# A change to a kernel

A Trainium2 kernel in raw Bass. Each change is traced through the code before it is run; then its result is given, and at the end why.

## The inputs

From the reference program:

~~~python
D_MODEL = 2048
BATCH = 1
SEQ = 256
DEPTH = 1
DEC_BATCH = 8
DEC_SEQ = 8
PAST_LEN = 1024
PAGE_SIZE = 128
N_HEADS = 16
HEAD_DIM = 64
KV_HEADS = 4
NSA_WIDTH = N_HEADS * HEAD_DIM
KV_WIDTH = KV_HEADS * HEAD_DIM
ROT_DIM = HEAD_DIM // 4
ROPE_THETA = 500000.0
L_CMP = 32
STRIDE = 16
CMP_R = L_CMP // STRIDE
CMP_HIDDEN = 128
L_SEL = 64
SEL_RATIO = L_SEL // STRIDE
SEL_INNER = (L_SEL - L_CMP) // STRIDE + 1
TOP_N = 16
WINDOW = 512
WIN_QB = 128
SEL_QB = 32
SGU_WIDTH = D_MODEL // 2
SGU_GROUPS = 8
SGU_GROUP_DIM = SGU_WIDTH // SGU_GROUPS
CHUNK = 128
MIX_WIDTH = NSA_WIDTH + SGU_WIDTH
IN_COLS = NSA_WIDTH + 6 * KV_WIDTH + 3 * N_HEADS + 2 * SGU_WIDTH
N_MEM = 256
MEM_HEADS = 4
MEM_HEAD_DIM = 128
MEM_WIDTH = MEM_HEADS * MEM_HEAD_DIM
N_GROUPS = 4
EXPERTS_PER_GROUP = 4
N_EXPERTS = N_GROUPS * EXPERTS_PER_GROUP
TOP_K_IN_GROUP = 2
EXPERT_FF = 512
EPS = 1e-6
NEG_INF = -1e30
BIG = 1e9
kernel_name = 'nsa_gmlp_hybrid_step'
~~~

The reference program's inputs, by name, type and shape:

~~~text
x_prompt: float32 [1, 256, 2048]
x_sample: float32 [8, 8, 2048]
cache_cmp_k: float32 [1, 80, 128, 4, 64]
cache_cmp_v: float32 [1, 80, 128, 4, 64]
cache_sel_k: float32 [1, 80, 128, 4, 64]
cache_sel_v: float32 [1, 80, 128, 4, 64]
cache_win_k: float32 [1, 8, 512, 4, 64]
cache_win_v: float32 [1, 8, 512, 4, 64]
cache_mem_k: float32 [1, 8, 256, 4, 128]
cache_mem_v: float32 [1, 8, 256, 4, 128]
page_table: int32 [8, 8]
mem_prompt: float32 [1, 256, 2048]
w_in: float32 [1, 2048, 4656]
g_attn_norm: float32 [1, 2048]
pe_cmp_k: float32 [1, 32, 64]
w_cmp_k1: float32 [1, 2048, 128]
w_cmp_k2: float32 [1, 128, 64]
pe_cmp_v: float32 [1, 32, 64]
w_cmp_v1: float32 [1, 2048, 128]
w_cmp_v2: float32 [1, 128, 64]
g_sgu_v: float32 [1, 1024]
w_sgu: float32 [1, 8, 128, 128]
b_sgu: float32 [1, 8, 128]
g_nsa_out: float32 [1, 1024]
g_sgu_out: float32 [1, 1024]
w_out: float32 [1, 2048, 2048]
g_mem_norm: float32 [1, 2048]
g_mem_src: float32 [1, 2048]
w_mem_q: float32 [1, 2048, 512]
w_mem_k: float32 [1, 2048, 512]
w_mem_v: float32 [1, 2048, 512]
w_mem_o: float32 [1, 512, 2048]
g_moe_norm: float32 [1, 2048]
w_router_group: float32 [1, 2048, 4]
w_router_expert: float32 [1, 2048, 16]
w_exp_gate: float32 [1, 16, 2048, 512]
w_exp_up: float32 [1, 16, 2048, 512]
w_exp_down: float32 [1, 16, 512, 2048]
g_final: float32 [2048]
~~~

## The kernel

This version passes the check below. Parts that the changes do not touch are left out, as marked.

~~~python
from contextlib import ExitStack, contextmanager
import concourse.bass as bass
import numpy as np
from concourse import mybir
F32 = mybir.dt.float32
I32 = mybir.dt.int32
ALU = mybir.AluOpType
ACT = mybir.ActivationFunctionType
AX = mybir.AxisListType.X
D = 2048
P = 128
KC = D // P
SEQ = 256
NB = 8
NT = 8
NS = NB * NT
# ... lines 17 to 19 left out
NH = 16
HD = 64
NG = 4
NJ = NH // NG
KVW = NG * HD
ROT = 16
STRIDE = 16
CH = 128
# ... lines 28 to 30 left out
NCP = NSUBP - 1
STRIDE_ROWS = PAGE // STRIDE
LSEL = 64
NBLK = PAST // LSEL
WIN = 512
SW = 1024
SG = 8
IN_COLS = 4656
NMEM = 256
MH = 4
MD = 128
MW = MH * MD
NE = 16
FF = 512
EPS = 1e-6
# ... lines 46 to 53 stand in the diff
    p = np.arange(P)
    rows = np.zeros((TILES, P))
    rows[0], rows[1] = p, P + p
    rows[2] = PAST + p % NT
    freqs = np.float32(500000.0) ** (-np.arange(ROT // 2, dtype=np.float32) / np.float32(ROT // 2))
    ang = rows.astype(np.float32)[:, :, None] * freqs[None, None, :].astype(np.float32)
# ... lines 60 to 85 left out
        "first": np.tile(4.0 - np.arange(4), (P, 1)),
        "tile_over": np.tile(np.array([-1.0, NS, 2 * NS, 3 * NS, 4 * NS]), (P, 1)),
        "before": np.tile((np.arange(NE)[None, :] < np.arange(NE)[:, None]).reshape(1, -1) * 1.0, (P, 1)),
# ... lines 89 to 105 left out
        self.sem, self.n, self.turn, self.eng = sem, 0, 0, None
    def on(self, eng):
        self.eng = eng
        return self
    def link(self, ins):
        self.n += 1
        ins.then_inc(self.sem, 1)
        self.eng.wait_ge(self.sem, self.turn + self.n)
    @contextmanager
    def loop(self, i, turns, per):
        start, self.turn = self.n, i * per
        yield
        assert self.n - start == per, self.n - start
        self.n, self.turn = start + turns * per, 0
def trunk(nc, A, out, scratch, const_at):
    top = ExitStack()
    with top:
        def sb(scope, name, shape, dt=F32):
            return scope.enter_context(nc.sbuf_tensor(name, shape, dt))
        kept_sems, phase_sems = [], []
        def sem(name, keep=False):
            handle = nc.alloc_semaphore(name=name)
            (kept_sems if keep else phase_sems).append(handle)
            return handle
# ... lines 130 to 133 left out
        bank2 = [top.enter_context(nc.psum_tensor(f"bank2_{i}", [P, 1024], F32)) for i in range(4)]
        bank = [bank2[i // 2][:, 512 * (i % 2):512 * (i % 2) + 512] for i in range(8)]
# ... lines 136 to 143 left out
        ident = cst("ident")
        gain_attn = sb(top, "gain_attn", [P, KC])
# ... lines 146 to 149 left out
        mem_kT = sb(top, "mem_kT", [P, MH, NMEM])
        mem_kv = sb(top, "mem_kv", [P, 2, 2 * MW])
        window_out = sem("window_out", True)
# ... lines 153 to 155 left out
            def _(sp):
                sp.dma_start(const[:, :], A["const"]).then_inc(const_loaded, 16)
                for dst, src in ((gain_attn, "g_attn_norm"), (gain_src, "g_mem_src"), (gain_mem, "g_mem_norm"),
                                 (gain_moe, "g_moe_norm")):
                    sp.dma_start(dst[:, :], A[src][0].rearrange("(p c) -> p c", c=KC)).then_inc(const_loaded, 16)
                sp.dma_start(gain_mix[0:64, :], A["g_nsa_out"][0].rearrange("(p c) -> p c", c=KC)).then_inc(const_loaded, 16)
                sp.dma_start(gain_mix[64:128, :], A["g_sgu_out"][0].rearrange("(p c) -> p c", c=KC)).then_inc(const_loaded, 16)
                sp.wait_ge(const_loaded, 16 * 7)
        cmp_rows = sb(top, "cmp_rows", [P, NB // 2], I32)
# ... lines 165 to 170 left out
                def _(sp):
                    sp.dma_start(pages_T[:, :], A["page_table"].rearrange("(i u) n -> (u n) i", u=2), allow_slow_non_contiguous=True).then_inc(pages_in, 16)
                @block.vector
                def _(dve):
                    dve.wait_ge(pages_in, 16)
                    dve.tensor_copy(pages_f[:, :], pages_T[:, :]).then_inc(pages_cast, 1)
                    dve.wait_ge(pages_spread, 1)
                    dve.tensor_scalar(cmp_rows[:, :], bank[7][:, 0:NB // 2], float(STRIDE_ROWS), cst("row_of"), ALU.mult, ALU.add).then_inc(rows_known, 1)
                @block.tensor
                def _(pe):
                    pe.wait_ge(pages_cast, 1)
                    pe.matmul(bank[7][:, 0:NB // 2], cst("page_of")[0:2 * NPG, :], pages_f[:, :], start=True, stop=True).then_inc(pages_spread, 1)
        def norm_transpose(tag, tiles, segs, stores=(), ahead=(), last=()):
# ... lines 184 to 187 left out
            with ExitStack() as scope:
# ... lines 189 to 193 left out
                def _(act):
                    for i, (src, _, _, loaded) in enumerate(tiles):
                        if loaded:
                            act.wait_ge(*loaded)
                        for j, (a, b) in enumerate(segs):
# ... lines 199 to 201 left out
                            act.activation(junk, src[:, a:b], ACT.Square,
                                           accum_out=ms[:, k:k + 1]).then_inc(squared, 1)
                    act.wait_ge(scaled, 1)
                    act.activation(ms[:, :], ms[:, :], ACT.Sqrt).then_inc(rooted, 1)
                @block.vector
                def _(dve):
                    own = dve_steps.on(dve)
                    dve.wait_ge(squared, n * ns)
                    dve.tensor_scalar(ms[:, :], ms[:, :], 1.0 / width, EPS, ALU.mult, ALU.add).then_inc(scaled, 1)
                    dve.wait_ge(rooted, 1)
                    own.link(dve.reciprocal(ms[:, :], ms[:, :]))
                    def normalise(i):
                        if i >= 2:
                            dve.wait_ge(turned, 4 * (i - 1))
                            if stores:
                                dve.wait_ge(stored[i % 2], 16 * (i // 2))
                        for j, (a, b) in enumerate(segs):
                            k = i * ns + j
# ... lines 220 to 230 stand in the diff
                            normalise(i)
                        if i >= 1:
                            drain(i - 1)
                @block.tensor
                def _(pe):
                    for i in range(n):
# ... lines 237 to 239 left out
                        for c in range(KC):
                            mm = pe.transpose(bank[(i % 2) * 4 + c // 4][:, (c % 4) * P:(c % 4) * P + P],
                                              hn[:, i % 2, c:D:KC], ident)
                            if c % 4 == 3:
                                mm.then_inc(turned, 1)
# ... lines 245 to 257 left out
        def transpose_jobs(tag, jobs, loads=(), after=None):
# ... lines 259 to 263 left out
                def _(sp):
                    for dst, src in loads:
                        sp.dma_start(dst, src).then_inc(loaded, 16)
# ... lines 267 to 288 left out
                def _(act):
                    copies(act, act.copy, 0)
                @block.vector
                def _(dve):
                    copies(dve, dve.tensor_copy, 1)
        def project(tag, hT, toks, plan, wbuf, residual=False, chunks=KC, aside=None, first=None, x_loaded=None):
# ... lines 295 to 305 left out
            with nc.Block() as block:
                @block.sync
                def _(sp):
                    def load(u, i, w, width, dst):
                        sp.wait_ge(ready[u], i * toks)
                        sp.dma_start(wbuf[u][:, 0:chunks, 0:width], w).then_inc(loaded[u], 16)
# ... lines 312 to 357 left out
                def _(dve):
                    if x_loaded:
                        dve.wait_ge(*x_loaded)
                    def take(u, i, w, width, dst):
                        for r in range(0, toks) if residual else range(1, toks, 2):
# ... lines 363 to 366 left out
                            if residual:
                                half = width // 2
# ... lines 369 to 374 left out
        with ExitStack() as scope:
            hmT = sb(scope, "hmT", [P, KC, NMEM])
            wbuf = [sb(scope, f"w_mem{u}", [P, KC, 512]) for u in range(2)]
            mem_w_loaded = sem("mem_w_loaded")
            with ExitStack() as inner:
                mem_x = sb(inner, "mem_x", [P, 2, D])
                mem_loaded = sem("mem_loaded")
                with nc.Block() as block:
                    @block.sync
                    def _(sp):
                        sp.dma_start(mem_x[:, :, :], A["mem_prompt"][0].rearrange("(r p) n -> p r n", p=P)).then_inc(mem_loaded, 16)
                norm_transpose("mem_src", [(mem_x[:, r, :], gain_src, hmT[:, :, r * P:(r + 1) * P], (mem_loaded, 16))
                                           for r in range(2)], [(0, D)], ahead=[(wbuf[0][:, :, :], w_view("w_mem_k"), mem_w_loaded)])
            project("mem_kv", hmT, 2, (0, None, [
# ... lines 389 to 400 stand in the diff
                with nc.Block() as block:
                    @block.sync
                    def _(sp):
                        sp.dma_start(x0[0:NS, 2, :], A["x_sample"].rearrange("b t n -> (b t) n")).then_inc(x_loaded, 16)
                        for r in range(2):
                            sp.dma_start(x0[:, r, :], A["x_prompt"][0, r * P:(r + 1) * P, :]).then_inc(x_loaded, 16)
                    @block.vector
                    def _(dve):
                        dve.memset(x0[NS:P, 2, :], 0.0)
# ... lines 410 to 496 stand in the diff
                    own.link(dve.reciprocal(vms[:, :], vms[:, :]))
                    dve.wait_ge(vgain_loaded, 16)
                    for r in range(TILES):
# ... lines 500 to 555 stand in the diff
        vc = sb(attn, "vc", [NCS, NB, KVW])
        vc_p = sb(attn, "vc_p", [NCP, KVW])
        pages = sb(attn, "pages", [1, NB * NPG], I32)
        with ExitStack() as scope:
            rawg = sb(scope, "rawg", [P, 2, STRIDE * KVW // 2])
            subT = sb(scope, "subT", [P, 8, 512])
            w1 = sb(scope, "w1", [P, 2, KC, CH])
            w2k = sb(scope, "w2k", [P, P])
            w2v = sb(scope, "w2v", [P, HD])
            pe_rows = sb(scope, "pe_rows", [KC, 2, P])
            peT = sb(scope, "peT", [P, 2, KC])
            pe_bias = sb(scope, "pe_bias", [P, 2])
            hid = sb(scope, "hid", [P, 504])
            cw_loaded, pe_turned, pe_copied, pe_summed, pe_ready, pages_loaded = (sem(x) for x in (
# ... lines 570 to 580 left out
            with nc.Block() as block:
                @block.sync
                def _(sp):
                    for u, kind in enumerate("kv"):
                        sp.dma_start(w1[:, u, :, :], A[f"w_cmp_{kind}1"][0].rearrange("(m p) h -> p m h", p=P)).then_inc(cw_loaded, 16)
                        sp.dma_start(pe_rows[:, u, :], A[f"pe_cmp_{kind}"][0].rearrange("(m l) d -> m (l d)", m=KC)).then_inc(cw_loaded, 16)
                    for n in range(2):
                        sp.dma_start(w2k[:, HD * n:HD * n + HD], A["w_cmp_k2"][0]).then_inc(cw_loaded, 16)
                    sp.dma_start(w2v[:, :], A["w_cmp_v2"][0]).then_inc(cw_loaded, 16)
                    sp.dma_start(pages[:, :], A["page_table"].rearrange("b n -> (b n)").unsqueeze(0)).then_inc(pages_loaded, 16)
                    for u in range(2):
                        src = out[("cmp_k_p", "cmp_v_p")[u]][0, 0].rearrange("(n s) g d -> n (s g d)", s=STRIDE)
                        for v in range(2):
                            sp.wait_ge(regrouped[v], NB + u - 1)
                        sp.dma_start(raw[0:NSUBP, u, :], src).then_inc(prompt_loaded[u], 16)
                    sp.wait_ge(pages_loaded, 16)
                @block.gpsimd
                def _(pool):
                    for turn in range(2, NB):
                        for v in range(2):
                            pool.wait_ge(regrouped[v], turn - 1)
# ... lines 602 to 618 stand in the diff
                            pe.wait_ge(regrouped[q // 4], turn + 1)
                        if turn * 4 + q // 2 > 1:
                            pe.wait_ge(sub_copied[q % 2], turn * 4 + q // 2 - 1)
                        for g in range(NG):
                            a = g * 512 + (q % 4) * P
                            mm = pe.transpose(bank[q % 4][:, g * n:g * n + n], rawg[0:n, q // 4, a:a + P], ident[0:n, 0:n])
                        mm.then_inc(sub_turned, 1)
                    def hidden(turn, q):
                        n, u = rows_of(turn), turn % 2
                        heads, nk = heads_of(turn)
# ... lines 629 to 632 left out
                        for r in range(2):
                            mm = pe.matmul(bank[4 + u][:, 0:heads * nk], w1[:, u, 8 * r + q, :], x[:, :, r:r + nk],
                                           start=(q == 0 and r == 0), stop=(q == 7 and r == 1))
                        if q == 7:
                            mm.then_inc(hid_summed, 1)
# ... lines 638 to 643 stand in the diff
                            mm = pe.matmul(bank[6][:, 0:heads * nk], w2k[:, :], hid[:, 0:heads * nk], start=True, stop=True)
                        else:
                            for k in range(heads):
                                mm = pe.matmul(bank[7][0:nk, HD * k:HD * k + HD], hid[:, nk * k:nk * k + nk], w2v[:, :],
                                               start=True, stop=True)
# ... lines 649 to 654 stand in the diff
                            if turn + 1 < TURNS:
                                turn_block(turn + 1, q)
# ... lines 657 to 659 left out
                def regroup(eng, copy, v, turn):
                    n, u = rows_of(turn), turn % 2
                    if turn < NB:
                        eng.wait_ge(raw_loaded[u], turn // 2 * 16 + 16)
                    else:
                        eng.wait_ge(prompt_loaded[u], 16)
                    if turn:
                        eng.wait_ge(sub_turned, (turn - 1) * 8 + 4 * v + 4)
                    half = raw[0:n, u, v * 2048:v * 2048 + 2048]
                    copy(rawg[0:n, v, :].rearrange("p (g s d) -> p g s d", g=NG, d=HD),
                         half.rearrange("p (s g d) -> p g s d", g=NG, d=HD)).then_inc(regrouped[v], 1)
# ... lines 671 to 675 left out
                def _(act):
                    regroup(act, act.copy, 0, 0)
                    for turn in range(TURNS + 1):
# ... lines 679 to 686 left out
                        if not turn:
                            act.wait_ge(pe_ready, 1)
                            continue
                        done = turn - 1
                        heads, nk = heads_of(done)
                        act.wait_ge(hid_summed, done + 1)
                        if done:
                            act.wait_ge(kv_made, done)
                        act.activation(hid[:, 0:heads * nk], bank[4 + done % 2][:, 0:heads * nk], ACT.Silu,
                                       bias=pe_bias[:, done % 2:done % 2 + 1]).then_inc(hid_ready, 1)
# ... lines 697 to 706 stand in the diff
                        dve.wait_ge(kv_made, turn + 1)
                        if turn % 2 == 0:
                            n = NCP if prompt else 2 * NCS
                            for h in range(2):
                                rows = slice(64 * h, 64 * h + 64)
                                src = bank[6][rows, 0:NG * n].rearrange("p (c g n) -> p c g n", c=2, g=2)[:, :, h, :]
                                dst = kcT_p[rows, :, :] if prompt else kcT[rows, :, i * n:i * n + n]
                                ins = dve.tensor_copy(dst, src)
                        elif prompt:
                            ins = dve.tensor_copy(vc_p[:, :], bank[7][0:NCP, 0:KVW])
                        else:
                            ins = dve.tensor_copy(vc[:, 2 * i:2 * i + 2, :].rearrange("p b (g d) -> p g b d", g=NG),
                                                  bank[7][0:NCS, :].rearrange("p (g b d) -> p g b d", g=NG, b=2))
                        ins.then_inc(kv_kept, 1)
                    for turn in range(TURNS):
                        for q in (1, 3):
                            copy_block(dve, dve.tensor_copy, turn, q)
                        if turn >= 2:
# ... lines 725 to 730 stand in the diff
                    keep(TURNS - 1)
        end_of_era()
        raw_scope.close()
        gates_ht = sb(attn, "gates_ht", [P, NB, 3])
        qr_bd = sb(attn, "qr_bd", [P, 2, NB, P])
# ... lines 736 to 749 left out
                def _(sp):
                    for h in range(NH):
                        sp.dma_start(gates_ht[h * NT:(h + 1) * NT, :, :],
                                     scratch["gates"][:, 3 * h:3 * h + 3].rearrange("(b t) c -> t b c", b=NB)).then_inc(gates_loaded, 16)
# ... lines 754 to 791 left out
                def _(act):
                    act.wait_ge(cmp_centred, 1)
                    act.activation(pc[:, :, :], sc[:, :, :], ACT.Exp).then_inc(cmp_exp, 1)
# ... lines 795 to 1026 left out
                def _(sp):
                    for b in range(NB):
                        sp.dma_start(scratch["moe_y"][b * NT:b * NT + NT, 0:SW].rearrange("t (h d) -> h t d", d=HD), o_s[:, b, :]).then_inc(o_stored, 16)
                    sp.wait_ge(o_stored, 16 * NB)
                    sp.dma_start(mix[0:NS, 2, 0:SW], scratch["moe_y"][0:NS, 0:SW]).then_inc(o_placed, 16)
                    sp.wait_ge(o_placed, 16)
# ... lines 1033 to 1101 left out
                def _(pool):
                    for n, (r, g, kind) in enumerate(STEPS):
                        if kind == 0:
                            c_mul = cst("cmp_mul", to="p (r k) -> p r k", r=2)[:, r, :].unsqueeze(1).to_broadcast([P, NJ, NCP])
                            pool.wait_ge(exp_c_ready, n // 2 + 1)
                            pool.tensor_tensor(s_c[:, :, :], s_c[:, :, :], c_mul, ALU.mult).then_inc(c_ready, 1)
# ... lines 1108 to 1173 left out
                def _(pool):
                    pool.memset(mix[NS:P, 2, :], 0.0)
# ... lines 1176 to 1216 left out
        wbuf = [sb(w_out_scope, f"w_out{u}", [P, KC, 512]) for u in range(2)]
        with nc.Block() as block:
            @block.sync
            def _(sp):
                sp.dma_start(x[0:NS, 2, :], A["x_sample"].rearrange("b t n -> (b t) n")).then_inc(x_again, 16)
                sp.dma_start(x[:, 0:2, :], A["x_prompt"][0].rearrange("(r p) n -> p r n", p=P)).then_inc(x_again, 16)
                sp.dma_start(wbuf[0][:, :, :], w_view("w_out")[:, :, 0:512]).then_inc(w_out_loaded, 16)
            @block.vector
            def _(dve):
                dve.memset(x[NS:P, 2, :], 0.0)
# ... lines 1227 to 1252 left out
                        def _(pe):
                            pe.wait_ge(wq_loaded, 16)
                            for h in range(MH):
                                for c in range(KC):
                                    mm = pe.matmul(bank[h][:, 0:TILES * P], w_q[:, c, h * MD:(h + 1) * MD], hT[:, c, :],
                                                   start=(c == 0), stop=(c == KC - 1))
                                mm.then_inc(hq_made, 1)
                        @block.vector
                        def _(dve):
                            for h in range(MH):
                                dve.wait_ge(hq_made, h + 1)
                                dve.tensor_copy(hqT[:, h, :], bank[h][:, 0:TILES * P])
# ... lines 1265 to 1332 left out
                    def _(act):
                        for n in range(4):
                            act.wait_ge(max_ready, n + 1)
                            for j in range(PARTS[n]):
                                act.activation(s[:, j, :], s[:, j, :], ACT.Exp, bias=stat[:, 0, j:j + 1],
                                               accum_out=stat[:, 1, j:j + 1]).then_inc(exp_ready, 1)
                            copy_blocks(act, act.copy, 0, n)
# ... lines 1340 to 1393 left out
        with ExitStack() as scope:
# ... lines 1395 to 1401 left out
            PAIRS = 2 * TILES
# ... lines 1403 to 1409 left out
            both = sb(scope, "both", [P, TILES, NE])
            wts = sb(scope, "wts", [P, TILES, 2])
            over = sb(scope, "over", [P, NE, 5])
            tiles = sb(scope, "tiles", [P, NE])
# ... lines 1414 to 1453 left out
                def _(act):
                    act.wait_ge(g_centred, 1)
                    act.activation(eg[:, :, :], eg[:, :, :], ACT.Exp).then_inc(g_exp, 1)
                    act.wait_ge(e_centred, 1)
                    act.activation(m[:, 5, :], m[:, 4, :], ACT.Exp).then_inc(e_exp, 1)
# ... lines 1459 to 1503 left out
                    L(dve.tensor_tensor(prior[:, :, :], cst("before", to="p (e f) -> p e f", e=NE),
                                        tiles[:, :].unsqueeze(1).to_broadcast([P, NE, NE]), ALU.mult))
# ... lines 1506 to 1717 left out
_SCRATCH = {"gates": (NS, 48), "hn": (SEQ + NS, D), "slots": ((3 * NE + 1) * P, 4), "moe_y": (2 * TILES * P, D)}
# ... lines 1719 to 1731 left out
    scratch = {n: nc.dram_tensor(f"scratch_{n}", shape, F32, kind="Internal").ap() for n, shape in _SCRATCH.items()}
# ... lines 1733 to 1735 left out
~~~

## The check

Each version is built for the chip and then run in the instruction-level simulator with its race detector on. The run must end, and the outputs must be finite and agree with the reference within bounds. A version can fail by a data race, a semaphore race, a deadlock, NaN or inf, wrong values, a read of memory that it has not written, or a refusal by the build. The simulator fills memory that was never written with NaN and refuses most reads of bytes that still belong to an earlier tile.

## Change 1, to the kernel above

~~~diff
--- before.py
+++ after.py
@@ -46,8 +46,11 @@
 NEG = -1e30
 SCALE = HD ** -0.5
 MSCALE = MD ** -0.5
-C_Q, C_KC, C_VC, C_KS, C_VS, C_KW, C_VW, C_G, C_U, C_V = 0, 1024, 1280, 1536, 1792, 2048, 2304, 2560, 2608, 3632
+Q_COLS = 1024
+Z_COLS = IN_COLS - Q_COLS
+C_KC, C_VC, C_KS, C_VS, C_KW, C_VW, C_G, C_U, C_V = 0, 256, 512, 768, 1024, 1280, 1536, 1584, 2608
 TILES = 3
+TOK = SEQ + NS
 TURNS_MAX = NE + 2 * (SEQ + NS) // NS
 BLANK = 1 << 20
 def shape_constants():
@@ -220,11 +223,12 @@
                             dve.tensor_scalar(hn[:, i % 2, a:b], tiles[i][0][:, a:b], ms[:, k:k + 1], None,
                                               ALU.mult).then_inc(normed, 1)
                     def drain(i):
+                        rows = tiles[i][2].shape[-1]
                         for j in range(4):
                             dve.wait_ge(turned, 4 * i + j + 1)
                             dve.tensor_tensor(tiles[i][2][:, 4 * j:4 * j + 4, :],
-                                              bank[(i % 2) * 4 + j].rearrange("p (c r) -> p c r", c=4),
-                                              tiles[i][1][:, 4 * j:4 * j + 4].unsqueeze(2).to_broadcast([P, 4, P]),
+                                              bank[(i % 2) * 4 + j].rearrange("p (c r) -> p c r", c=4)[:, :, 0:rows],
+                                              tiles[i][1][:, 4 * j:4 * j + 4].unsqueeze(2).to_broadcast([P, 4, rows]),
                                               ALU.mult).then_inc(drained, 1)
                     for i in range(n + 1):
                         if i < n:
@@ -389,12 +393,23 @@
                 (w_view("w_mem_k"), 512, lambda r: mem_kv[:, r, 0:512]),
                 (w_view("w_mem_v"), 512, lambda r: mem_kv[:, r, 512:1024])]), wbuf, first=mem_w_loaded)
         attn = top.enter_context(ExitStack())
-        Z = sb(attn, "Z", [P, TILES, IN_COLS])
+        raw_scope = top.enter_context(ExitStack())
+        raw = raw_scope.enter_context(nc.sbuf_tensor("raw", [P, 2, STRIDE * KVW], F32, side="right"))
+        raw_loaded = [sem(f"raw_loaded{u}", True) for u in range(2)]
+        def gather_cmp(pool, turn):
+            u, i = turn % 2, turn // 2
+            pool.indirect_dma_start(out=raw[:, u, :], out_offset=None,
+                                    in_=A[("cache_cmp_k", "cache_cmp_v")[u]][0].rearrange("p (n s) g d -> (p n) (s g d)", s=STRIDE),
+                                    in_offset=bass.IndirectOffsetOnAxis(ap=cmp_rows[:, i:i + 1], axis=0)).then_inc(raw_loaded[u], 16)
+        Z = sb(attn, "Z", [P, TILES, Z_COLS])
+        qT = sb(attn, "qT", [P, 8, TOK])
+        qrT = sb(attn, "qrT", [P, 8, TOK])
+        kT = sb(attn, "kT", [P, 4, TOK])
         with ExitStack() as scope:
-            hT = sb(scope, "hT", [P, KC, TILES * P])
-            wbuf = [sb(scope, "w_in0", [P, KC, 512])]
+            hT = sb(scope, "hT", [P, KC, TOK])
             w_in = w_view("w_in")
             w_in_loaded = sem("w_in_loaded")
+            first_w = raw[:, :, :].rearrange("p u (c n) -> p (u c) n", n=512)
             with ExitStack() as inner:
                 x0 = sb(inner, "x0", [P, TILES, D])
                 x_loaded = sem("x_loaded")
@@ -410,87 +425,216 @@
                     @block.gpsimd
                     def _(pool):
                         pool.memset(Z[NS:P, 2, :], 0.0)
-                norm_transpose("attn", [(x0[:, r, :], gain_attn, hT[:, :, r * P:(r + 1) * P], (x_loaded, 48))
+                norm_transpose("attn", [(x0[:, r, :], gain_attn, hT[:, :, r * P:min(r * P + P, TOK)], (x_loaded, 48))
                                         for r in range(TILES)], [(0, D)],
-                               ahead=[(wbuf[0][:, :, :], w_in[:, :, 0:512], w_in_loaded)])
-            wbuf.append(sb(scope, "w_in1", [P, KC, 512]))
-            def shift_windows(act):
-                for cache, dst in (("cache_win_k", "win_k_s"), ("cache_win_v", "win_v_s")):
-                    act.dma_start(out[dst][0, :, 0:WIN - NT].rearrange("b (s t) g d -> b s (t g d)", s=NT),
-                                  A[cache][0, :, NT:WIN].rearrange("b (s t) g d -> b s (t g d)", s=NT)).then_inc(window_out, 16)
-            project("w_in", hT, TILES, (4, lambda i, u: (w_in[:, :, bass.ds(i * 1024 + u * 512, 512)], 512,
-                                                       lambda r: Z[:, r, bass.ds(i * 1024 + u * 512, 512)]), [
-                (w_in[:, :, 4096:4608], 512, lambda r: Z[:, r, 4096:4608]),
-                (w_in[:, :, 4608:IN_COLS], 48, lambda r: Z[:, r, 4608:IN_COLS])]), wbuf, aside=shift_windows, first=w_in_loaded)
-        qT = sb(attn, "qT", [P, 8, TILES * P])
-        qrT = sb(attn, "qrT", [P, 8, TILES * P])
-        kT = sb(attn, "kT", [P, 4, TILES * P])
-        state_out = sem("state_out")
-        raw_scope = top.enter_context(ExitStack())
-        raw = raw_scope.enter_context(nc.sbuf_tensor("raw", [P, 2, STRIDE * KVW], F32, side="right"))
-        raw_loaded = [sem(f"raw_loaded{u}", True) for u in range(2)]
-        def gather_cmp(pool, turn):
-            u, i = turn % 2, turn // 2
-            pool.indirect_dma_start(out=raw[:, u, :], out_offset=None,
-                                    in_=A[("cache_cmp_k", "cache_cmp_v")[u]][0].rearrange("p (n s) g d -> (p n) (s g d)", s=STRIDE),
-                                    in_offset=bass.IndirectOffsetOnAxis(ap=cmp_rows[:, i:i + 1], axis=0)).then_inc(raw_loaded[u], 16)
-        with ExitStack() as scope:
-            QQ = sb(scope, "QQ", [P, TILES, 1024])
-            QR = sb(scope, "QR", [P, TILES, 1024])
+                               ahead=[(first_w, w_in[:, :, 0:512], w_in_loaded)])
+            wbuf = [first_w, sb(scope, "w_in1", [P, KC, 512])]
+            QQ = sb(scope, "QQ", [P, TILES, 512])
+            QR = sb(scope, "QR", [P, TILES, 512])
             vgain = sb(scope, "vgain", [P, SW])
-            with ExitStack() as inner:
-                ta = sb(inner, "rope_a", [P, 256])
-                tb = sb(inner, "rope_b", [P, 256])
-                vjunk = sb(inner, "vjunk", [P, SW])
-                vms = sb(inner, "vms", [P, TILES])
-                q_copied, v_squared, v_scaled, v_rooted = (sem(x) for x in ("q_copied", "v_squared", "v_scaled", "v_rooted"))
-                roped, gated, v_ready, vgain_loaded = (sem(x) for x in ("roped", "gated", "v_ready", "vgain_loaded"))
-                block = inner.enter_context(nc.Block())
+            ta = sb(scope, "rope_a", [P, 128])
+            tb = sb(scope, "rope_b", [P, 128])
+            vjunk = sb(scope, "vjunk", [P, SW])
+            vms = sb(scope, "vms", [P, TILES])
+            loaded = [w_in_loaded, sem("w_in_loaded1")]
+            ready = [sem(f"w_in_ready{u}") for u in range(2)]
+            taken_a, taken_d, roped, turned, v_squared, v_scaled, v_rooted, v_ready, gated, vgain_loaded, state_out, blank_q = (sem("w_in_" + x) for x in (
+                "taken_a", "taken_d", "roped", "turned", "v_squared", "v_scaled", "v_rooted", "v_ready", "gated", "vgain_loaded", "state_out", "blank_q"))
+            copied = [sem(f"w_in_copied{v}") for v in range(2)]
+            GUV = [C_G, C_G + 420, C_G + 840, C_G + 1260, C_G + 1680, Z_COLS]
+            Q0, KS, Q1, KW, KC_, V2, V1, UV, U1, GU = range(10)
+            COLS = {Q0: (0, 512), Q1: (512, 512), KS: (Q_COLS + C_KS, 512), KW: (Q_COLS + C_KW, 512), KC_: (Q_COLS + C_KC, 512)}
+            for n in range(5):
+                COLS[V2 + n] = (Q_COLS + GUV[4 - n], GUV[5 - n] - GUV[4 - n])
+            NT_IN = len(COLS)
+            def tok_rows(r):
+                return P if r < 2 else NS
+            def q_jobs(c):
+                return [([(j, src[0:tok_rows(r), r, P * j:P * j + P]) for j in range(NJ)], tok_rows(r), dst[:, 4 * c:4 * c + 4, r * P:r * P + tok_rows(r)])
+                        for r in range(TILES) for src, dst in ((QQ, qT), (QR, qrT))]
+            k_jobs = [([(n, Z[0:tok_rows(r), r, col:col + P]) for n, col in enumerate((C_KS, C_KS + P, C_KW, C_KW + P))], tok_rows(r),
+                       kT[:, :, r * P:r * P + tok_rows(r)]) for r in range(TILES)]
+            m_jobs = [([(h, mem_kv[:, r, h * MD:(h + 1) * MD]) for h in range(MH)], P, mem_kT[:, :, r * P:(r + 1) * P]) for r in range(2)]
+            JOBS = {KS: m_jobs + q_jobs(0), KW: q_jobs(1), KC_: k_jobs}
+            J_BEFORE = {n: sum(len(JOBS.get(m, ())) for m in range(n)) for n in range(NT_IN + 1)}
+            def copy_jobs(eng, copy, v, n):
+                for k, (_, rows, dst) in enumerate(JOBS.get(n, ()), J_BEFORE[n]):
+                    if k % 2 == v:
+                        eng.wait_ge(turned, k + 1)
+                        copy(dst, bank[3 + 4 * v][:, :].rearrange("p (c r) -> p c r", c=4)[:, :, 0:rows]).then_inc(copied[v], 1)
+            with nc.Block() as block:
+                @block.sync
+                def _(sp):
+                    stored = [0]
+                    def store(dst, src):
+                        stored[0] += 1
+                        sp.dma_start(dst, src).then_inc(state_out, 16)
+                    def state(kind, col):
+                        for r in range(2):
+                            store(out[kind + "_p"][0, 0, r * P:(r + 1) * P].rearrange("r g d -> r (g d)"),
+                                  Z[:, r, col:col + KVW])
+                    def state_s(kind, col):
+                        store(out[kind + "_s"][0].rearrange("b t g d -> (b t) (g d)"),
+                              Z[0:NS, 2, col:col + KVW])
+                    def window(kind, col):
+                        state(kind, col)
+                        for b in range(NB):
+                            store(out[kind + "_s"][0, b, WIN - NT:WIN].rearrange("t g d -> t (g d)"),
+                                  Z[b * NT:(b + 1) * NT, 2, col:col + KVW])
+                    def load(n):
+                        a, width = COLS[n]
+                        if n >= 2:
+                            sp.wait_ge(ready[n % 2], TILES * (n // 2))
+                        sp.dma_start(wbuf[n % 2][:, :, 0:width], w_in[:, :, a:a + width]).then_inc(loaded[n % 2], 16)
+                    load(1)
+                    sp.dma_start(vgain[:, :], A["g_sgu_v"][0].partition_broadcast(P)).then_inc(vgain_loaded, 16)
+                    for n, kind in enumerate(("mem_k_p", "mem_v_p")):
+                        for r in range(2):
+                            store(out[kind][0, 0, r * P:(r + 1) * P].rearrange("r h d -> r (h d)"),
+                                  mem_kv[:, r, n * MW:(n + 1) * MW])
+                    for n in range(2, NT_IN):
+                        load(n)
+                        done = n - 2
+                        if done in (KS, KW, KC_):
+                            sp.wait_ge(taken_a, done + 1)
+                            sp.wait_ge(taken_d, done + 1)
+                            if done != KC_:
+                                sp.wait_ge(roped, done + 1)
+                        if done == KS:
+                            for kind, col in (("sel_k", C_KS), ("sel_v", C_VS)):
+                                state(kind, col)
+                                state_s(kind, col)
+                        if done == KW:
+                            window("win_k", C_KW)
+                            window("win_v", C_VW)
+                        if done == KC_:
+                            for kind, col in (("cmp_k", C_KC), ("cmp_v", C_VC)):
+                                state(kind, col)
+                                state_s(kind, col)
+                    sp.wait_ge(v_ready, TILES)
+                    store(out["sgu_v_s"][0].rearrange("b t n -> (b t) n"), Z[0:NS, 2, C_V:C_V + SW])
+                    sp.wait_ge(gated, 1)
+                    store(scratch["gates"], Z[0:NS, 2, C_G:C_G + 48])
+                    sp.wait_ge(state_out, 16 * stored[0])
                 @block.gpsimd
                 def _(pool):
+                    pool.memset(QQ[NS:P, 2, :], 0.0).then_inc(blank_q, 1)
+                    pool.wait_ge(ready[0], TILES * (NT_IN // 2))
                     for turn in range(2):
                         gather_cmp(pool, turn)
+                @block.tensor
+                def _(pe):
+                    def multiply(n):
+                        u, width = n % 2, COLS[n][1]
+                        half = width // 2
+                        pe.wait_ge(loaded[u], n // 2 * 16 + 16)
+                        if n >= 2:
+                            pe.wait_ge(taken_a, n - 1)
+                            if n - 2 <= KC_:
+                                pe.wait_ge(taken_d, n - 1)
+                        for r in range(TILES):
+                            for c in range(KC):
+                                w = wbuf[u][:, c, 0:width]
+                                if n in (Q0, Q1):
+                                    w = w.rearrange("p (g j d) -> p j g d", g=2, j=NJ)
+                                if r < 2:
+                                    mm = pe.matmul(bank[4 * u + r][:, 0:width], hT[:, c, r * P:(r + 1) * P], w, start=(c == 0), stop=(c == KC - 1))
+                                    continue
+                                for h in range(2):
+                                    part = w[:, 2 * h:2 * h + 2] if n in (Q0, Q1) else w[:, h * half:(h + 1) * half]
+                                    mm = pe.matmul(bank[4 * u + r][64 * h:64 * h + 64, 0:half], hT[:, c, r * P:r * P + NS], part,
+                                                   start=(c == 0), stop=(c == KC - 1))
+                            mm.then_inc(ready[u], 1)
+                    def turn_blocks(n):
+                        for k, (blocks, rows, _) in enumerate(JOBS.get(n, ()), J_BEFORE[n]):
+                            if k == J_BEFORE[n] + (len(m_jobs) if n == KS else 0):
+                                pe.wait_ge(taken_a, n)
+                                pe.wait_ge(roped, n)
+                            if k >= 2:
+                                pe.wait_ge(copied[k % 2], k // 2)
+                            for j, src in blocks:
+                                mm = pe.transpose(bank[3 + 4 * (k % 2)][:, j * P:j * P + rows], src, ident[0:rows, 0:rows])
+                            mm.then_inc(turned, 1)
+                    for n in range(NT_IN):
+                        multiply(n)
+                        turn_blocks(n)
                 @block.scalar
                 def _(act):
                     own = act_steps.on(act)
-                    for r in range(TILES):
-                        for c in range(2):
-                            a = C_Q + 512 * c
-                            for dst in (QR, QQ):
-                                act.copy(dst[:, r, 512 * c:512 * c + 512].rearrange("p (j g d) -> p g j d", j=NJ, g=2),
-                                         Z[:, r, a:a + 512].rearrange("p (g j d) -> p g j d", j=NJ, g=2)).then_inc(q_copied, 1)
-                    own.link(act.activation(Z[:, :, C_U:IN_COLS], Z[:, :, C_U:IN_COLS], ACT.Gelu_apprx_tanh))
-                    for r in range(TILES):
-                        if r:
-                            act.wait_ge(v_squared, r)
-                        act.activation(vjunk[:, :], Z[:, r, C_V:C_V + SW], ACT.Square,
-                                       accum_out=vms[:, r:r + 1]).then_inc(v_squared, 1)
+                    act.wait_ge(blank_q, 1)
+                    act.wait_ge(ready[0], 1)
+                    for cache, dst in (("cache_win_k", "win_k_s"), ("cache_win_v", "win_v_s")):
+                        act.dma_start(out[dst][0, :, 0:WIN - NT].rearrange("b (s t) g d -> b s (t g d)", s=NT),
+                                      A[cache][0, :, NT:WIN].rearrange("b (s t) g d -> b s (t g d)", s=NT)).then_inc(window_out, 16)
+                    def take(n):
+                        u, (a, width) = n % 2, COLS[n]
+                        z, half = a - Q_COLS, width // 2
+                        for r in (0, 2) if n in (KS, KW, KC_) else range(TILES):
+                            act.wait_ge(ready[u], TILES * (n // 2) + r + 1)
+                            src = bank[4 * u + r]
+                            if n == Q1 and r == 0:
+                                act.wait_ge(turned, J_BEFORE[KS + 1])
+                                act.wait_ge(taken_d, KS + 1)
+                            if n in (Q0, Q1):
+                                dst = QQ[:, r, :]
+                            else:
+                                dst = Z[:, r, z:z + width]
+                            pieces = [(dst, src[:, 0:width])] if r < 2 else [(dst[0:NS, 0:half], src[0:NS, 0:half]), (dst[0:NS, half:width], src[NS:P, 0:half])]
+                            for to, of in pieces:
+                                ins = act.activation(to, of, ACT.Gelu_apprx_tanh) if n > KC_ and n != GU else act.copy(to, of)
+                        ins.then_inc(taken_a, 1)
+                    for n in range(NT_IN):
+                        take(n)
+                        if n == UV:
+                            act.wait_ge(taken_a, n + 1)
+                            for r in range(TILES):
+                                if r:
+                                    act.wait_ge(v_squared, r)
+                                act.activation(vjunk[:, :], Z[:, r, C_V:C_V + SW], ACT.Square,
+                                               accum_out=vms[:, r:r + 1]).then_inc(v_squared, 1)
+                            act.wait_ge(v_scaled, 1)
+                            act.activation(vms[:, :], vms[:, :], ACT.Sqrt).then_inc(v_rooted, 1)
+                        copy_jobs(act, act.copy, 0, n)
+                    act.wait_ge(taken_a, NT_IN)
+                    act.activation(Z[:, :, C_U:GUV[1]], Z[:, :, C_U:GUV[1]], ACT.Gelu_apprx_tanh)
                     act.activation(Z[:, :, C_G:C_G + 48], Z[:, :, C_G:C_G + 48], ACT.Sigmoid).then_inc(gated, 1)
-                    act.wait_ge(v_scaled, 1)
-                    act.activation(vms[:, :], vms[:, :], ACT.Sqrt).then_inc(v_rooted, 1)
                 @block.vector
                 def _(dve):
                     own = dve_steps.on(dve)
                     cos2 = cst("cos2", to="p (r n) -> p r n", r=TILES)
                     sin2 = cst("sin2", to="p (r n) -> p r n", r=TILES)
-                    def rope(x, r, n, like):
-                        def over(v):
-                            while len(v.shape) < len(x.shape):
-                                v = v.unsqueeze(1)
-                            return v.to_broadcast(list(x.shape[:-1]) + [v.shape[-1]])
-                        a, b = like(ta[:, 0:n * ROT]), like(tb[:, 0:n * ROT])
-                        dve.tensor_tensor(a, x, over(cos2[:, r, :]), ALU.mult)
-                        ix = tuple([slice(None)] * (len(x.shape) - 1))
-                        dve.tensor_tensor(b[ix + (slice(0, 8),)], x[ix + (slice(8, 16),)], over(sin2[:, r, 0:8]), ALU.mult)
-                        own.link(dve.tensor_tensor(b[ix + (slice(8, 16),)], x[ix + (slice(0, 8),)], over(sin2[:, r, 8:16]), ALU.mult))
+                    def rope(x, r, heads):
+                        a, b = (t[:, 0:heads * ROT].rearrange("p (h d) -> p h d", d=ROT) for t in (ta, tb))
+                        over = lambda v, k: v.unsqueeze(1).to_broadcast([P, heads, k])
+                        dve.tensor_tensor(a, x, over(cos2[:, r, :], ROT), ALU.mult)
+                        dve.tensor_tensor(b[:, :, 0:8], x[:, :, 8:16], over(sin2[:, r, 0:8], 8), ALU.mult)
+                        own.link(dve.tensor_tensor(b[:, :, 8:16], x[:, :, 0:8], over(sin2[:, r, 8:16], 8), ALU.mult))
                         own.link(dve.tensor_tensor(x, a, b, ALU.add))
-                    dve.wait_ge(q_copied, 4 * TILES)
-                    for r in range(TILES):
-                        rope(QR[:, r, :].rearrange("p (h d) -> p h d", d=HD)[:, :, 0:ROT], r, NH,
-                             lambda v: v.rearrange("p (h d) -> p h d", d=ROT))
-                        rope(Z[:, r, C_KS:C_KS + 1024].rearrange("p (k h d) -> p k h d", k=2, d=HD)[:, :, 0:NG, 0:ROT], r, 2 * NG,
-                             lambda v: v.rearrange("p (k h d) -> p k h d", k=2, d=ROT))
-                    dve.sem_inc(roped, 1)
+                    def take(n):
+                        u, (a, width) = n % 2, COLS[n]
+                        z = a - Q_COLS
+                        if n in (Q0, Q1):
+                            if n == Q1:
+                                dve.wait_ge(turned, J_BEFORE[KS + 1])
+                            dve.wait_ge(taken_a, n + 1)
+                            dve.tensor_copy(QR[:, :, :], QQ[:, :, :]).then_inc(taken_d, 1)
+                            dve.wait_ge(taken_d, n + 1)
+                            for r in range(TILES):
+                                rope(QR[:, r, :].rearrange("p (h d) -> p h d", d=HD)[:, :, 0:ROT], r, 2 * NJ)
+                        else:
+                            dve.wait_ge(ready[u], TILES * (n // 2) + 2)
+                            dve.tensor_copy(Z[:, 1, z:z + width], bank[4 * u + 1][:, 0:width]).then_inc(taken_d, 1)
+                            if n == KC_:
+                                return
+                            dve.wait_ge(taken_d, n + 1)
+                            dve.wait_ge(taken_a, n + 1)
+                            for r in range(TILES):
+                                rope(Z[:, r, z:z + KVW].rearrange("p (h d) -> p h d", d=HD)[:, :, 0:ROT], r, NG)
+                        dve.sem_inc(roped, 1)
+                    for n in range(NT_IN):
+                        if n <= KC_:
+                            take(n)
+                        copy_jobs(dve, dve.tensor_copy, 1, n)
                     dve.wait_ge(v_squared, TILES)
                     dve.tensor_scalar(vms[:, :], vms[:, :], 1.0 / SW, EPS, ALU.mult, ALU.add).then_inc(v_scaled, 1)
                     dve.wait_ge(v_rooted, 1)
@@ -500,56 +644,8 @@
                         v = Z[:, r, C_V:C_V + SW]
                         dve.scalar_tensor_tensor(out=v, in0=v, scalar=vms[:, r:r + 1], in1=vgain[:, :],
                                                  op0=ALU.mult, op1=ALU.mult).then_inc(v_ready, 1)
-                @block.sync
-                def _(sp):
-                    stored = [0]
-                    def store(dst, src):
-                        stored[0] += 1
-                        sp.dma_start(dst, src).then_inc(state_out, 16)
-                    sp.dma_start(vgain[:, :], A["g_sgu_v"][0].partition_broadcast(P)).then_inc(vgain_loaded, 16)
-                    def state(kind, col):
-                        for r in range(2):
-                            store(out[kind + "_p"][0, 0, r * P:(r + 1) * P].rearrange("r g d -> r (g d)"),
-                                         Z[:, r, col:col + KVW])
-                    def state_s(kind, col):
-                        store(out[kind + "_s"][0].rearrange("b t g d -> (b t) (g d)"),
-                                     Z[0:NS, 2, col:col + KVW])
-                    for kind, col in (("cmp_k", C_KC), ("cmp_v", C_VC), ("sel_v", C_VS)):
-                        state(kind, col)
-                        state_s(kind, col)
-                    state("win_v", C_VW)
-                    for n, kind in enumerate(("mem_k_p", "mem_v_p")):
-                        for r in range(2):
-                            store(out[kind][0, 0, r * P:(r + 1) * P].rearrange("r h d -> r (h d)"),
-                                         mem_kv[:, r, n * MW:(n + 1) * MW])
-                    sp.wait_ge(roped, 1)
-                    state("sel_k", C_KS)
-                    state_s("sel_k", C_KS)
-                    state("win_k", C_KW)
-                    for kind, col in (("win_k_s", C_KW), ("win_v_s", C_VW)):
-                        for b in range(NB):
-                            store(out[kind][0, b, WIN - NT:WIN].rearrange("t g d -> t (g d)"),
-                                         Z[b * NT:(b + 1) * NT, 2, col:col + KVW])
-                    sp.wait_ge(gated, 1)
-                    store(scratch["gates"], Z[0:NS, 2, C_G:C_G + 48])
-                    sp.wait_ge(v_ready, TILES)
-                    store(out["sgu_v_s"][0].rearrange("b t n -> (b t) n"), Z[0:NS, 2, C_V:C_V + SW])
-                    sp.wait_ge(state_out, 16 * stored[0])
             def bank_view(n):
                 return lambda b: b[:, 0:n * P].rearrange("p (c r) -> p c r", c=n)
-            jobs = []
-            for r in range(TILES):
-                rows = slice(r * P, (r + 1) * P)
-                for src, dst in ((QQ, qT), (QR, qrT)):
-                    for c in range(2):
-                        jobs.append(([(P, P, j * P, src[:, r, (4 * c + j) * P:(4 * c + j + 1) * P]) for j in range(NJ)],
-                                     [(dst[:, 4 * c:4 * c + 4, rows], bank_view(4))]))
-                jobs.append(([(P, P, n * P, Z[:, r, col:col + P]) for n, col in enumerate((C_KS, C_KS + P, C_KW, C_KW + P))],
-                             [(kT[:, :, rows], bank_view(4))]))
-            for r in range(2):
-                jobs.append(([(P, P, h * P, mem_kv[:, r, h * MD:(h + 1) * MD]) for h in range(MH)],
-                             [(mem_kT[:, :, r * P:(r + 1) * P], bank_view(4))]))
-            transpose_jobs("qk", jobs)
         end_of_era()
         kcT = sb(attn, "kcT", [P, 2, NB * NCS])
         kcT_p = sb(attn, "kcT_p", [P, 2, NCP])
@@ -602,17 +698,6 @@
                         gather_cmp(pool, turn)
                 @block.tensor
                 def _(pe):
-                    pe.wait_ge(cw_loaded, 16 * 7)
-                    for u in range(2):
-                        mm = pe.transpose(bank[0][:, 16 * u:16 * u + KC], pe_rows[:, u, :], ident[0:KC, 0:KC])
-                    mm.then_inc(pe_turned, 1)
-                    pe.wait_ge(pe_copied, 1)
-                    for u in range(2):
-                        for m in range(KC):
-                            mm = pe.matmul(bank[1][:, u:u + 1], w1[:, u, m, :], peT[:, u, m:m + 1],
-                                           start=(m == 0), stop=(m == KC - 1))
-                    mm.then_inc(pe_summed, 1)
-                    pe.wait_ge(pe_ready, 1)
                     def turn_block(turn, q):
                         n = rows_of(turn)
                         if q % 4 == 0:
@@ -638,6 +723,8 @@
                     def keys_values(turn):
                         heads, nk = heads_of(turn)
                         pe.wait_ge(hid_ready, turn + 1)
+                        if turn == 0:
+                            pe.wait_ge(pe_ready, 1)
                         if turn >= 2:
                             pe.wait_ge(kv_kept, turn - 1)
                         if turn % 2 == 0:
@@ -649,6 +736,16 @@
                         mm.then_inc(kv_made, 1)
                     for q in range(8):
                         turn_block(0, q)
+                    pe.wait_ge(cw_loaded, 16 * 7)
+                    for u in range(2):
+                        mm = pe.transpose(bank[7][:, 16 * u:16 * u + KC], pe_rows[:, u, :], ident[0:KC, 0:KC])
+                    mm.then_inc(pe_turned, 1)
+                    pe.wait_ge(pe_copied, 1)
+                    for u in range(2):
+                        for m in range(KC):
+                            mm = pe.matmul(bank[6][:, u:u + 1], w1[:, u, m, :], peT[:, u, m:m + 1],
+                                           start=(m == 0), stop=(m == KC - 1))
+                    mm.then_inc(pe_summed, 1)
                     for turn in range(TURNS):
                         for q in range(8):
                             hidden(turn, q)
@@ -697,10 +794,11 @@
                 @block.vector
                 def _(dve):
                     regroup(dve, dve.tensor_copy, 1, 0)
-                    dve.wait_ge(pe_turned, 1)
-                    dve.tensor_copy(peT[:, :, :], bank[0][:, 0:32].rearrange("p (u m) -> p u m", u=2)).then_inc(pe_copied, 1)
-                    dve.wait_ge(pe_summed, 1)
-                    dve.tensor_copy(pe_bias[:, :], bank[1][:, 0:2]).then_inc(pe_ready, 1)
+                    def bias():
+                        dve.wait_ge(pe_turned, 1)
+                        dve.tensor_copy(peT[:, :, :], bank[7][:, 0:32].rearrange("p (u m) -> p u m", u=2)).then_inc(pe_copied, 1)
+                        dve.wait_ge(pe_summed, 1)
+                        dve.tensor_copy(pe_bias[:, :], bank[6][:, 0:2]).then_inc(pe_ready, 1)
                     def keep(turn):
                         i = turn // 2
                         prompt = turn >= NB
@@ -725,6 +823,8 @@
                             keep(turn - 2)
                         for q in (5, 7):
                             copy_block(dve, dve.tensor_copy, turn, q)
+                        if turn == 0:
+                            bias()
                         if turn + 1 < TURNS:
                             regroup(dve, dve.tensor_copy, 1, turn + 1)
                     keep(TURNS - 2)
~~~

### Trace

1. Hunks in order.
- Constants: `Z` loses the 1024 q columns (`Z_COLS` = 3632), offsets shift down, `TOK` = 320.
- `drain`: width becomes `rows`, 64 for tile 2.
- Allocation: `raw`, `qT`, `qrT`, `kT` come before the projection; `first_w` views `raw` as `wbuf[0]`.
- Main hunk: one block for ten weight panels `n` = 0..9; matmuls in banks `4u+r`, transposes in banks 3 and 7; semaphores `loaded`, `ready`, `taken_a`, `taken_d`, `roped`, `turned`, `copied`, `blank_q`, `gated`.
- Removal of the old store block and `transpose_jobs("qk")`.
- Compression: the bias work moves from banks 0, 1 to banks 7, 6, after `turn_block(0, q)`; the vector side becomes `bias()`.

2. Shapes and space. `raw` holds 2×4096 floats, that is 16×512, matching `first_w`. `GUV` = 1584, 2004, 2424, 2844, 3264, 3632; widths 368, 420, 420, 420, 420; halves 184, 210. `GU` covers 1584..2004, with 48 gate columns and u from 1632, which the tail activations `C_U:GUV[1]` and `C_G:C_G + 48` handle. v begins at 2608, inside panel `UV` (2424..2844), so v is complete after `take(UV)`. Bytes printed: Z 43584, qT and qrT 20480, kT 5120, raw 32768, hT 20480, w_in1 32768, QQ and QR 12288, vgain and vjunk 8192, ta and tb 1024, mem_kT and mem_kv 12288: 188992, about 185 KiB. The `const` size is left out, so the total cannot be formed.

3. Job numbering. `KS`=1 has 2+6 jobs, `KW`=3 has 6, `KC_`=4 has 3. `J_BEFORE` = 0, 0, 8, 8, 14, 17. `q_jobs` order per r is QQ then QR, so even k reads QQ (copied by ACT from bank 3), odd k reads QR (DVE, bank 7). `pe.wait_ge(copied[k % 2], k // 2)`: k=2 waits copied[0]≥1 (k=0), k=9 waits copied[1]≥4 (k=1,3,5,7), k=16 waits copied[0]≥8. Banks 3 and 7 are guarded.

4. Do matmuls overwrite a bank being read? `multiply(n)` waits `taken_a ≥ n-1`, which is take(n−2), and `taken_d ≥ n-1` while n−2 ≤ 4. `taken_d` rises once per n ≤ 4. For n=6: taken_a≥5, taken_d≥5. For n=9: taken_a≥8; DVE reads no bank there. ACT reads bank `4u+r` after `ready[u] ≥ 3(n//2)+r+1` while PE writes bank `4u+r+1`: distinct banks.

5. Tile 2 accumulation. The two groups h=0, 1 both use `start=(c == 0)` in one bank, on partitions 0..63 and 64..127. The Trainium skill, "PSUM — Partial Sum Buffer", states that groups in different quadrants of one bank are independent; these occupy quadrants 0–1 and 2–3. They are column tiles sharing K=128 rows. The copy `dst[0:NS, half:width]` from `src[NS:P, 0:half]` shifts 64 partitions with one input from PSUM; whether the builder accepts the shift, and the 4-D moving operand `p j g d`, the Trainium skill does not say.

6. Transposes versus rope. n=1: at k=2 PE waits `taken_a ≥ 1`, `roped ≥ 1` (Q0). n=3: `roped ≥ 3` (Q0, KS, Q1). n=4: `roped ≥ 4` includes KW. `dve.sem_inc(roped, 1)` follows `own.link`, whose wait holds the queue until the last add completes. Each rope of Z waits both `taken_d` and `taken_a ≥ n+1`.

7. Reuse of QQ and QR for Q1. ACT waits `turned ≥ 8` and `taken_d ≥ 2` before rewriting QQ; DVE waits `turned ≥ 8` and `taken_a ≥ 3` before rewriting QR. Rows 64..127 of tile 2 in QQ come from the memset behind `blank_q`, which ACT waits on before `taken_a` first rises; DVE inherits that order. Deadlock test: PE at n=1, k=2 needs copied[0]≥1; ACT runs take(1) first, needing ready[1]≥3, already raised by `multiply(1)`. DVE take(1) needs taken_a≥2, from ACT take(1), before its copy_jobs. k=3 needs copied[1]≥1 after DVE's take(1), which needs nothing from PE's transposes. No cycle.

8. Weights and `raw`. `load(n)` waits `ready[n%2] ≥ 3(n//2)`: n=2 gives 3, n=9 gives 12. One DMA per buffer is in flight per semaphore. The gather waits `ready[0] ≥ 15`, reached after panels 0, 2, 4, 6, 8; the last reader of `first_w` is done. `loaded[0]` first reaches 16 from the `ahead` load.

9. Stores. After `load(3)` (done=1) SP waits taken_a≥2, taken_d≥2, roped≥2; these need only panels 0, 1. After `load(5)`: roped≥4. After `load(6)`: taken≥5. DVE's v tail comes after copy_jobs(4); `v_squared ≥ 3` arrives in ACT's n=7, and ACT then waits `v_scaled`, which DVE can give. DVE's in-place write of v follows `v_rooted`, after the squares. `window_out` writes rows 0..503 and `window` rows 504..511.

10. Tail of ACT. `act.wait_ge(taken_a, NT_IN)` covers take(9). Then `act.activation(Z[:, :, C_U:GUV[1]], ..., Gelu)` carries no increment; the Sigmoid behind it raises `gated` on disjoint columns 1584..1632. Is the Gelu read later unordered? The Trainium skill, "TensorE: Matmul & The Clock Gate", states the ScalarE queue is strict FIFO; readers sit after the block end and `end_of_era()`, whose body is left out. The passing code leaves unsignalled writes before a block end too (`dve.memset(x0[NS:P, 2, :]`), which alone proves nothing, but no printed reader lies inside this block. Multi-instruction `take` signals on the last copy only, on the same FIFO engine; `vjunk` rewrites wait on `v_squared`; Sqrt waits `v_scaled`.

11. `ta`/`tb` across ropes: each rope ends in a link, so the next write follows completed reads. For `KS` and `KW`, DVE's `tensor_copy(Z[:, 1...` is followed by a wait on `taken_d`.

12. Compression. Bank 7 is written by the bias transposes, read by DVE (`pe_copied`), and PE waits `pe_copied` before going on; later `keys_values` writes follow. Bank 6 is read under `pe_ready`, waited in `keys_values(0)`. `bias()` runs after DVE's four copies of turn 0; of DVE and ACT, PE's `turn_block(0, q)` needs only copies of turn 0 and the first `regroup` of each. ACT's `pe_ready` wait at turn 0 comes after lines left out. `regroup(dve, 1)` follows `bias()`, and PE needs it only after `pe_summed`. `hidden(0, q)` reads `w1` after `cw_loaded`; its wait for `subT` is left out. `turn_block(0)` needs no compression weights.

13. Narrower `qT`, `qrT`, `kT` (320 columns): later readers are left out; sample tokens sit at 256..319, all written by r=2 jobs of 64 rows. q layout `p j g d` equals the old `(j g d)`; tile 2 halves take j 0–1 and 2–3.

14. No fault follows from the printed lines. The riskiest new access is the gather into `raw` while it serves as `wbuf[0]`, closed by `pool.wait_ge(ready[0], TILES * (NT_IN // 2))`. Residual risks, in order: SBUF space or the partition-shifted copy at build, then an unseen read past column 320. The forecast is a pass.

Verdict before the run: it passes the check (chance of passing: 66 in 100).

### Result

The version passed the check. It also gave the right result on a Trainium2 chip.

## Why change 1 passed

A near version failed with a data race:

~~~text
PsumBankConflict: PSUM bank conflict (core 0): Activation READ(bank2_0) and the earlier DVE READ(bank2_0) both use PSUM bank 0, partitions 0-31, and nothing orders them: the earlier instruction is DVE instruction #36 and engine Activation is only synchronized with DVE instructions through #34.
Prior Instruction I-1389 : DVE TensorCopy wait:S[w_in_ready0]>=1 out=[dt.float32@QR_set:[[1536, 128], [1, 512]]] in=[dt.float32@bank2_0_set:[[1024, 128], [1, 512]]] 
Current Instruction I-1292 : ACT TensorCopy wait:S[w_in_ready0]>=1 out=[dt.float32@QQ_set:[[1536, 128], [1, 512]]] in=[dt.float32@bank2_0_set:[[1024, 128], [1, 512]]] 
~~~

From that version to this one:

~~~diff
--- before.py
+++ after.py
@@ -439,6 +439,6 @@
             loaded = [w_in_loaded, sem("w_in_loaded1")]
             ready = [sem(f"w_in_ready{u}") for u in range(2)]
-            taken_a, taken_d, roped, turned, v_squared, v_scaled, v_rooted, v_ready, gated, vgain_loaded, state_out = (sem("w_in_" + x) for x in (
-                "taken_a", "taken_d", "roped", "turned", "v_squared", "v_scaled", "v_rooted", "v_ready", "gated", "vgain_loaded", "state_out"))
+            taken_a, taken_d, roped, turned, v_squared, v_scaled, v_rooted, v_ready, gated, vgain_loaded, state_out, blank_q = (sem("w_in_" + x) for x in (
+                "taken_a", "taken_d", "roped", "turned", "v_squared", "v_scaled", "v_rooted", "v_ready", "gated", "vgain_loaded", "state_out", "blank_q"))
             copied = [sem(f"w_in_copied{v}") for v in range(2)]
             GUV = [C_G, C_G + 420, C_G + 840, C_G + 1260, C_G + 1680, Z_COLS]
@@ -519,4 +519,5 @@
                 @block.gpsimd
                 def _(pool):
+                    pool.memset(QQ[NS:P, 2, :], 0.0).then_inc(blank_q, 1)
                     pool.wait_ge(ready[0], TILES * (NT_IN // 2))
                     for turn in range(2):
@@ -561,4 +562,5 @@
                 def _(act):
                     own = act_steps.on(act)
+                    act.wait_ge(blank_q, 1)
                     act.wait_ge(ready[0], 1)
                     for cache, dst in (("cache_win_k", "win_k_s"), ("cache_win_v", "win_v_s")):
@@ -573,4 +575,5 @@
                             if n == Q1 and r == 0:
                                 act.wait_ge(turned, J_BEFORE[KS + 1])
+                                act.wait_ge(taken_d, KS + 1)
                             if n in (Q0, Q1):
                                 dst = QQ[:, r, :]
@@ -614,15 +617,6 @@
                             if n == Q1:
                                 dve.wait_ge(turned, J_BEFORE[KS + 1])
-                            else:
-                                dve.memset(QR[NS:P, 2, :], 0.0)
-                            for r in range(TILES):
-                                dve.wait_ge(ready[u], TILES * (n // 2) + r + 1)
-                                src = bank[4 * u + r]
-                                if r < 2:
-                                    ins = dve.tensor_copy(QR[:, r, :], src)
-                                else:
-                                    dve.tensor_copy(QR[0:NS, r, 0:256], src[0:NS, 0:256])
-                                    ins = dve.tensor_copy(QR[0:NS, r, 256:512], src[NS:P, 0:256])
-                            ins.then_inc(taken_d, 1)
+                            dve.wait_ge(taken_a, n + 1)
+                            dve.tensor_copy(QR[:, :, :], QQ[:, :, :]).then_inc(taken_d, 1)
                             dve.wait_ge(taken_d, n + 1)
                             for r in range(TILES):
~~~

The near version read the q panel out of PSUM twice. ACT's copy into `QQ` (I-1292) and DVE's copy into `QR` (I-1389) both waited only on `w_in_ready0 >= 1` and both read bank 0, partitions 0-31, with nothing between them. The Trainium skill, "PSUM — Partial Sum Buffer", states that two different engines on one bank and quadrant collide even when both only read; the message applies the same rule. The near version on a chip: not run.

The passing version leaves the q banks to ACT alone. DVE waits with `dve.wait_ge(taken_a, n + 1)` and fills `QR` from SBUF with `dve.tensor_copy(QR[:, :, :], QQ[:, :, :])`. For `KS`, `KW`, `KC_` the readers are split by bank: ACT takes `r in (0, 2)`, DVE takes `bank[4 * u + 1]`. In `copy_jobs` ACT reads bank 3 and DVE bank 7.

The new copy reads all 128 rows of `QQ`, and ACT writes only `0:NS` of tile 2; `pool.memset(QQ[NS:P, 2, :], 0.0)` with `act.wait_ge(blank_q, 1)` supplies the rest before `taken_a` first rises. `QQ` also gains DVE as a reader, so before panel `Q1` ACT waits `act.wait_ge(taken_d, KS + 1)`, which is 2 and covers DVE's `Q0` copy.

The trace in hindsight. Steps 2 and 10 carry false column numbers: they take `C_G` as 1584, but `C_G` is 1536 and `C_U` is 1584. So `GUV` is 1536, 1956, 2376, 2796, 3216, 3632, the first width is 416 with half 208, `GU` covers 1536..1956 with u from 1584, `UV` covers 2376..2796, and the Sigmoid of step 10 works on columns 1536..1584. Their conclusions still hold: v begins at 2608 inside `UV`, and the gate columns are disjoint from the Gelu's. Step 7 closed the `QQ` hazards: `blank_q` and `taken_d ≥ 2`. Step 4 tested banks as PE write against reader and never asked whether ACT and DVE read one bank, the near version's fault; that risk stayed closed unexamined, and step 14 ranked the gather into `raw` as riskiest instead. Steps 2, 10, 12 and 13 rested on left-out lines. The pass settles SBUF space, the partition-shifted PSUM copy, the 4-D moving operand and reads past column 320.

To carry over. When a change fuses PSUM evacuation across ACT and DVE, list for every bank which engines read it in each trip; two engines that read one bank and quadrant, released only by the same PE semaphore, collide, even read against read.
